# A change to a kernel

A Trainium2 kernel in raw Bass. Each change is traced through the code before it is run; then its result is given, and at the end why.

## The inputs

From the reference program:

~~~python
D_MODEL = 1024
BATCH = 1
SEQ = 512
DEPTH = 1
D_MIX = 2 * D_MODEL
D_CONV = D_MIX // 2
D_LRU = D_MIX - D_CONV
CONV_GROUPS = 8
LRU_HEADS = 8
LRU_HEAD_DIM = D_LRU // LRU_HEADS
CONV_KERNEL = 31
SHORT_CONV = 4
LRU_C = 8.0
D_IN = 3 * D_CONV + 2 * D_LRU
EPS = 1e-6
N_META = 16
GRID_W = 64
Q_BLOCK = 128
ROPE_THETA = 10000.0
MLA_HEADS = 4
Q_LORA = 256
KV_LORA = 128
NOPE_DIM = 128
ROPE_DIM = 64
V_DIM = 128
QK_DIM = NOPE_DIM + ROPE_DIM
GQA_HEADS = 4
GQA_KV_HEADS = 2
GQA_DIM = 128
AXIAL_HALF = GQA_DIM // 2
MLA_WIDTH = MLA_HEADS * V_DIM
GQA_WIDTH = GQA_HEADS * GQA_DIM
MIX_WIDTH = MLA_WIDTH + GQA_WIDTH
IN_SPLITS = (Q_LORA, KV_LORA, ROPE_DIM, GQA_HEADS * GQA_DIM, GQA_KV_HEADS * GQA_DIM, GQA_KV_HEADS * GQA_DIM)
IN_COLS = sum(IN_SPLITS)
IN_OFFSETS = tuple(int(o) for o in np.cumsum(IN_SPLITS)[:-1])
N_EXPERTS = 32
TOP_K = 4
D_FF = D_MODEL
SWIGLU_LIMIT = 7.0
SWIGLU_ALPHA = 1.702
RMS_EPS = 1e-6
LN_EPS = 1e-5
DEEPNORM_ALPHA = (2.0 * DEPTH) ** 0.25
def setup_inputs(seed=0):
    out = dict(first_inputs(seed))
    for name, value in second_inputs(seed + 1).items():
        if name != "x":
            out[name + "_2"] = value
    return out
def setup_inputs(seed=0):
    import zlib
    import numpy as np
    out = dict(_drawn_inputs(seed))
    spreads = {}
    factors = {'dw_b': 4.444,
     'cln_b': 6.888,
     'pw2_b': 3.803,
     'br': 8.0,
     'bi': 4.67,
     'g_q_a_2': 4.67,
     'g_q_gqa_2': 5.606,
     'g_k_gqa_2': 5.089,
     'b_router_2': 3.538,
     'b_gate_up_2': 8.0,
     'b_down_2': 6.41,
     'ln2_b_2': 2.853}
    for name, (base, spread) in spreads.items():
        noise = np.random.default_rng([zlib.crc32(name.encode()), seed]).standard_normal(out[name].shape)
        drawn = base * np.exp(spread * noise) if base else spread * noise
        out[name] = __import__('jax').numpy.asarray(drawn.astype(out[name].dtype))
    for name, factor in factors.items():
        out[name] = (out[name] * factor).astype(out[name].dtype)
    return out
~~~

## The kernel

This version passes the check below. Parts that the changes do not touch are left out, as marked.

~~~python
from contextlib import ExitStack
import math
import concourse.bass as bass
from concourse import mybir
F32 = mybir.dt.float32
F32R = mybir.dt.float32r
I32 = mybir.dt.int32
U32 = mybir.dt.uint32
ALU = mybir.AluOpType
ACT = mybir.ActivationFunctionType
AX = mybir.AxisListType
P = 128
D = 1024
KD = D // P
T = 512
TC = T // P
META = 16
# ... lines 18 to 23 left out
ALPHA = 2.0 ** 0.25
E = 32
TOPK = 4
# ... lines 27 to 30 left out
NONE = 4096.0
ITEMS = 64
BLOCKS = E * 4
# ... lines 34 to 52 left out
TILE = 2048
# ... lines 54 to 68 left out
SLOTS = 6
CHUNKS = 2 * EXPERT_TILES
SPLITS = 4
PAIRS = CHUNKS // 2
LEAD = SPLITS // 2
# ... lines 74 to 77 left out
class Steps:
    def __init__(self, eng, sem):
        self.eng, self.sem, self.n = eng, sem, 0
    def go(self, ins):
        self.n += 1
        ins.then_inc(self.sem, 1)
    def wait(self):
        self.eng.wait_ge(self.sem, self.n)
    def link(self, ins):
        self.go(ins)
        self.wait()
def program(nc, a, out, h1_dram, y_dram):
    slot_rows = nc.dram_tensor("slot_rows", (P * BLOCKS, 2), F32, kind="Internal").ap()
    slot_blocks = slot_rows.rearrange("(p b) w -> p b w", b=BLOCKS)
    with ExitStack() as ctx:
        sems = {}
        def sig(name):
            if name not in sems:
                sems[name] = ctx.enter_context(nc.semaphore(name))
            return sems[name]
        def sb(name, shape, dt=F32):
            return ctx.enter_context(nc.sbuf_tensor(name, shape, dt))
        ps = ctx.enter_context(nc.psum_tensor("ps", [P, 8, 512], F32))
# ... lines 101 to 110 left out
        with nc.sbuf_tensor("arena_head", [P, R_FROM], F32):
            with nc.sbuf_tensor("arena_r", [P, R_TO - R_FROM], F32R) as arena_r:
# ... lines 113 to 122 left out
        def cst(name, lo=0, hi=None, p=P):
            o, n = CONST[name]
            return const[0:p, o + lo:o + (n if hi is None else hi)]
# ... lines 126 to 128 left out
            def take(self, *shape, of=None):
                n = math.prod(shape)
                assert self.at + n <= ARENA, (self.at, n)
                v = arena[:, self.at:self.at + n] if of is None else of[:, self.at - R_FROM:self.at - R_FROM + n]
                self.at += n
                if len(shape) == 2:
                    v = v.rearrange("p (a b) -> p a b", b=shape[1])
                if len(shape) == 3:
                    v = v.rearrange("p (a b c) -> p a b c", b=shape[1], c=shape[2])
                return v
# ... lines 139 to 212 left out
        h1 = h
        h1T = Area(KD * T).take(2, KD, P)
        m3 = Area(0)
        xe = m3.take(D)
        ysb = m3.take(D)
        actv = m3.take(D)
        glu = m3.take(2, T)
        gsig = m3.take(2, T)
        oh = m3.take(TC, P)
        posm = m3.take(TC, E)
        assert m3.at <= AT_H - KD * E
        ext = Area(after_h).take(SLOTS - RING1, TILE)
        m3 = Area(after_h + (SLOTS - RING1) * TILE)
        ln_rows = m3.take(2, D)
        bdown_raw = m3.take(D)
        bdown = m3.take(D, of=arena_r)
        gT = m3.take(T, of=arena_r)
        mk = m3.take(TC * TOPK, E)
        mkt = m3.take(TC * TOPK, E)
        routed = m3.take(TC, E)
        gm4 = m3.take(TC, P)
        gmat = gm4[:, :, 0:E]
        logit = m3.take(TC, E)
        flags = m3.take(E, 3)
        fsum = m3.take(96)
        feq = m3.take(96)
        ftmp = m3.take(96)
        evb = m3.take(2, P)
        elist = m3.take(ITEMS)
# ... lines 242 to 252 stand in the diff
        used = [0]
        def col(name, n=None):
            if name not in cols:
                cols[name] = (used[0], n)
                used[0] += n
                assert used[0] <= 512
            o, n = cols[name]
# ... lines 260 to 262 left out
        x2_ss, unused = col("x2_ss", TC), col("unused", 1)
# ... lines 264 to 268 left out
        o_ss, o_ln, o_rstd = (col(n, 2 * TC) for n in ("o_ss", "o_ln", "o_rstd"))
        ln_ln, ln_rstd = (col(n, TC) for n in ("ln_ln", "ln_rstd"))
        nv0, gsum = col("nv0", TC), col("gsum", TC)
        ev, tv = col("ev", 1), col("tv", 1)
        spare, ln_shift = col("spare", 1), col("ln_shift", TC)
# ... lines 274 to 279 stand in the diff
        row_at = sb("row_at", [P, TC * TOPK], I32)
        bint = sb("bint", [1, ITEMS], I32)
        eint = sb("eint", [1, ITEMS], I32)
        nint = sb("nint", [1, 1], I32)
        def rows_of(t):
            return P if t < TC else META
        BANK_QN = [4 + j for j in range(HM)]
        ONE = cst("one")
        IDENT = cst("ident")
# ... lines 289 to 324 left out
        BIAS_BANK = (4, 5, 6, 2)
        loads_before = [len([n for n in range(N_PHASE1) if n % RING1 == s_]) if s_ < RING1 else 0 for s_ in range(SLOTS)]
        def both_rows(tt, e):
            ident = cst("ident")
            return tt(eo[:], ident[:, bass.ds(e, 1)].to_broadcast([P, P]), ident[:, bass.ds(e + E, 1)].to_broadcast([P, P]),
                      ALU.add).then_inc(sig("eo_ready"), 1)
# ... lines 331 to 372 left out
        def wait_alone(eng, sem, value):
            eng.wait_ge(sig("list_ready"), 1)
            eng.wait_ge(sem, value)
            eng.wait_ge(sig("list_ready"), 2)
        block = ctx.enter_context(nc.Block())
        @block.sync
        def _(sp):
            sp.dma_start(chan[:], a["chan"]).then_inc(sig("chan_in"), 16)
            for k in range(KD):
                sp.dma_start(hT[:, k, :], a["xT"][k * P:(k + 1) * P, :]).then_inc(sig("xT_in"), 16)
            sp.dma_start(const[:], a["const"]).then_inc(sig("const_in"), 16)
            def load(n, dst, src):
                if n >= RING1:
                    sp.wait_ge(*last_use(n - RING1))
                sp.dma_start(dst, src).then_inc(tile_ready[n % RING1], 16)
# ... lines 388 to 402 left out
            for n in range(N_IN2):
                g, kk = n // 2, n % 2
                lo, w = ((0, 448), (448, 512), (960, 512))[g]
                load(T_IN2 + n, tile(T_IN2 + n)[:, 0:4 * w].rearrange("p (k n) -> p k n", k=4),
                     a["w_in_2"][kk * 512:(kk + 1) * 512, lo:lo + w].rearrange("(k p) n -> p k n", p=P))
# ... lines 408 to 413 left out
            def expert_tile(j, e):
                x = ring[:, j % SLOTS, :] if j % SLOTS < RING1 else ext[:, j % SLOTS - RING1, :]
                if j < 8:
                    half, g = j // 4, j % 4
                    src = a["w_gate_up_2"][bass.ds(e, 1), g * 256:(g + 1) * 256, half * D:(half + 1) * D]
                else:
                    src = a["w_down_2"][bass.ds(e, 1), (j - 8) * 256:(j - 7) * 256, :]
                sp.dma_start(x.rearrange("p (k n) -> p k n", k=2), src.rearrange("o (k p) n -> p (o k) n", p=P)).then_inc(tile_ready[j % SLOTS], 16)
            for j in range(EXPERT_TILES):
                if j < RING1:
                    sp.wait_ge(*last_use(max(n for n in range(N_PHASE1) if n % RING1 == j)))
                elif j == RING1:
                    sp.wait_ge(sig("o_used"), TC + 2)
# ... lines 427 to 433 stand in the diff
                for j in range(EXPERT_TILES):
# ... lines 435 to 441 stand in the diff
                sp.wait_ge(sig("out_ready"), t + 1)
                sp.dma_start(out[t * P:(t + 1) * P, :], ybuf[t]).then_inc(sig("out_written"), 16)
            for q in range(2):
                sp.wait_ge(sig("out_ready"), TC + q)
                sp.dma_start(out[T - P:T, q * 512:(q + 1) * 512], ybuf[TC - 1][:, q * 512:(q + 1) * 512]).then_inc(sig("out_written"), 16)
            sp.wait_ge(sig("out_written"), 16 * (TC + 1))
        @block.gpsimd
        def _(pool):
            nc.gpsimd.memset(v[:, :, 0:TAPS - 1], 0.0).then_inc(sig("pads_zero"), 1)
            nc.gpsimd.memset(lxb[:, :, 0:STAPS - 1], 0.0).then_inc(sig("pads_zero"), 1)
            pst = Steps(pool, sig("pool_step"))
            G = nc.gpsimd
            pool.wait_ge(sig("c_act"), 3)
            z_, zz, se = lam_z, rate, nrate
            pst.link(G.tensor_tensor(zz, z_, z_, ALU.mult))
            pst.link(G.memset(se, 1.0 / 21))
            for q in range(19, 0, -2):
                pst.link(G.tensor_tensor(se, se, zz, ALU.mult))
                pst.link(G.tensor_scalar(se, se, 1.0 / q, None, ALU.add))
# ... lines 461 to 464 left out
            G.tensor_scalar(se, zz, -1.0, None, ALU.mult).then_inc(sig("rate"), 1)
            pool.wait_ge(sig("const_in"), 16)
            pool.wait_ge(sig("c_act"), 1)
            for k in range(KD):
                G.tensor_scalar(crep[:, k, :], cst("ones"), c_act[:, k:k + 1], None, ALU.mult).then_inc(sig("crep"), 1)
# ... lines 470 to 472 left out
            pool.wait_ge(sig("slots_made"), 2)
            pool.dma_start(slot_blocks, fill).then_inc(sig("slots_stored"), 16)
            pool.dma_start(slot_s, fill[:, 0, :]).then_inc(sig("slot_s_in"), 16)
            for j in range(KD):
                for q in range(1, FIRST_TAPS[j]):
# ... lines 478 to 481 left out
                    G.tensor_tensor(vc[:, j, :], vc[:, j, :], tap_out[:, at % 4, :], ALU.add).then_inc(sig("tap_added"), 1)
            pool.wait_ge(sig("slots_stored"), 16)
            pool.wait_ge(sig("u_taken"), N_IN)
            pool.dma_start(gate1[:], a["rows"][:, ROWS["gate_b"]:ROWS["gate_b"] + D].partition_broadcast(P)).then_inc(sig("gateb_in"), 16)
            pool.dma_start(x2[:], a["x"].rearrange("(t p) d -> p t d", p=P)).then_inc(sig("xtok_in"), 16)
            pool.wait_ge(sig("pw2_ready"), 2 * N_PW2)
            pool.dma_start(rows1.rearrange("p a b -> p (a b)"),
                           a["rows"][:, ROWS["final_g"]:ROWS["final_g"] + 3 * D].partition_broadcast(P)).then_inc(sig("rows1_in"), 16)
            pool.dma_start(h[0:META, TC, :], a["meta_tokens_2"][:, :]).then_inc(sig("meta_in"), 16)
            def load_rows(dst, name, n, signal):
                pool.dma_start(dst, a["rows"][:, ROWS[name]:ROWS[name] + n].partition_broadcast(P)).then_inc(signal, 16)
# ... lines 493 to 508 left out
            nc.gpsimd.memset(gm4[:, :, 3 * E:], 0.0).then_inc(sig("pads_zero"), 1)
            pool.wait_ge(sig("pads_zero"), 5)
            nc.gpsimd.memset(xe, 0.0).then_inc(sig("pads_zero"), 1)
            for t in range(TC):
                pool.wait_ge(sig("h1_ready"), t + 1)
                pool.dma_start(h1_dram[t * P:(t + 1) * P, :], h1[:, t, :]).then_inc(sig("h1_stored"), 16)
            load_rows(ln_rows[:, 0, :], "ln2_g", D, sig("ln_rows_in"))
            load_rows(ln_rows[:, 1, :], "ln2_b", D, sig("ln_rows_in"))
            pool.wait_ge(sig("pads_zero"), 6)
            pool.wait_ge(sig("h1_stored"), 16 * TC)
# ... lines 519 to 563 stand in the diff
        @block.tensor
        def _(pe):
            mm = nc.tensor.matmul
            def lru_gates(pe, j):
                b = 4 + 2 * (j % 2)
                pe.wait_ge(sig("xs"), j + 1)
# ... lines 570 to 575 left out
            def channel_mean(pe):
                pe.wait_ge(sig("gates_taken"), 16)
                for k in range(KD):
                    pe.wait_ge(sig("conv"), k + 1)
                    i = nc.tensor.matmul(ps[:, 4, :], cst("mean"), vc[:, k, :], start=(k == 0), stop=(k == KD - 1))
# ... lines 581 to 586 left out
            def attention(pe):
                mm = nc.tensor.matmul
                def scores(u):
# ... lines 590 to 594 left out
                    for lo, hi, bb in ((0, T, b), (T, L, b + 1)):
                        dst = ps[:, bb, 0:hi - lo]
# ... lines 597 to 611 left out
                def weigh(u):
# ... lines 613 to 616 left out
                    for c in range(LC):
# ... lines 618 to 622 left out
                        i = mm(ps[:, 6 + u % 2, 0:P], pT[0:r, u % 2, c * P:(c + 1) * P], val, start=(c == 0), stop=(c == LC - 1))
# ... lines 624 to 632 left out
                    if u + 2 < len(UNITS):
                        scores(u + 2)
                    weigh(u)
            def turn_o(t):
                pe.wait_ge(sig("o_norm"), 2 * (t + 1))
# ... lines 638 to 686 stand in the diff
                        w = split[:, w_, c % SPLITS, :]
                        for q in range(2):
                            m = mm(ps[:, banks + q, :], lhs[:, x_, k, :], w[:, q * 512:(q + 1) * 512], start=start, stop=stop)
                        return m
                    def pair(p, banks, lhs, k, start, stop):
                        for n_ in range(2):
                            c = 2 * p + n_
                            pe.wait_ge(sig("hi_ready"), i * CHUNKS + (c + 1))
                            product(c, banks, lhs, k + n_, 0, 0, start and n_ == 0, False)
                            product(c, banks, lhs, k + n_, 1, 0, False, False).then_inc(sig("hi_used"), 1)
                        pe.wait_ge(sig("lo_ready"), i * PAIRS + (LEAD + p + 1))
                        product(2 * p, banks, lhs, k, 0, 1, False, False)
                        product(2 * p + 1, banks, lhs, k + 1, 0, 1, False, stop).then_inc(sig("lo_used"), 1)
# ... lines 700 to 705 stand in the diff
                                    pe.wait_ge(sig("eo_ready"), i + 1)
                                for q in range(2):
                                    mm(ps[:, 2 * half + q, :], eo[:], bgu[:, half * D + q * 512:half * D + (q + 1) * 512], start=False, stop=False)
                            if half == 1 and p == 2:
                                pe.wait_ge(sig("act_ready"), i * 2 + 1)
                                turn(actv[:, 0:512], 6).then_inc(sig("at_ps"), 1)
                            pair(4 * half + p, 2 * half, xTs, 2 * p, p == 0, p == 3)
                    pe.wait_ge(sig("y_ready"), i + 1)
                    for p in range(4):
                        if p == 0:
                            pe.wait_ge(sig("at_lo"), i * 2 + 3)
                        if p == 1:
                            pe.wait_ge(sig("act_ready"), i * 2 + 2)
                            turn(actv[:, 512:1024], 6).then_inc(sig("at_ps"), 1)
                            pe.wait_ge(sig("gathered"), i * 16 + 32)
                            turn(xe[:, 0:512], 7).then_inc(sig("xt_ps"), 1)
                            turn(xe[:, 512:1024], 1).then_inc(sig("xt_ps"), 1)
                        if p == 2:
                            pe.wait_ge(sig("at_lo"), i * 2 + 4)
                        pair(8 + p, 4, aTs, 2 * p, p == 0, p == 3)
            pe.wait_ge(sig("const_in"), 16)
            for kk in range(KD):
                pe.wait_ge(sig("xsq"), kk + 1)
                mm(ps[:, 4, :], cst("mean"), rep[:, kk % 2, :], start=(kk == 0), stop=(kk == KD - 1)).then_inc(sig("xsq_summed"), 1)
# ... lines 730 to 749 left out
            for n in range(N_IN):
                if n >= 2:
                    pe.wait_ge(sig("u_taken"), n - 1)
                dst = [ps[:, 2 * (n % 2) + half, :] for half in range(2)]
# ... lines 754 to 824 left out
            def turn_h(i):
# ... lines 826 to 834 left out
                for k in range(KD):
                    dst = ps[:, b, k * META:(k + 1) * META] if t == TC else ps[:, b + k // 4, (k % 4) * P:(k % 4 + 1) * P]
                    m = nc.tensor.transpose(dst, h[0:r, t, k * P:(k + 1) * P], cst("ident", 0, r, r))
# ... lines 838 to 869 left out
                    i = nc.tensor.transpose(ps[:, 0, j * P:j * P + r], src, cst("ident", 0, r, r))
# ... lines 871 to 877 left out
                    i = nc.tensor.transpose(ps[:, bank, j * P:j * P + r], src[0:r, j * P:(j + 1) * P], cst("ident", 0, r, r))
# ... lines 879 to 926 left out
            def values(t):
# ... lines 928 to 932 left out
                bank = BANK_QN[t] if t < TC else 2
# ... lines 934 to 1010 left out
        def _(act):
# ... lines 1012 to 1266 left out
            def mix_high(i):
# ... lines 1268 to 1273 left out
                dst = split[:, 0, 2 * (n % 2):2 * (n % 2) + 2, :].rearrange("p a b -> p (a b)")
# ... lines 1275 to 1291 left out
            def h1_out(t):
                act.wait_ge(sig("h1T_ps"), t + 1)
                for q in range(2):
                    A(h1T[:, t % 2, 4 * q:4 * q + 4, :], ps[:, OUT_BANK[t] + q, :].rearrange("p (k n) -> p k n", k=4), ACT.Copy).then_inc(sig("h1T"), 1)
# ... lines 1296 to 1317 left out
                mix_high(i)
            h1_rstd(0)
            h1_rstd(1)
            h1_out(0)
            h1_rstd(2)
# ... lines 1323 to 1344 stand in the diff
            with act.Fori(0, n_items) as i:
                def split_high(lo, hi):
                    for c in range(lo, hi):
                        if c % 2 == 0:
                            j = c // 2
                            act.wait_ge(tile_ready[j % SLOTS], i * 32 + 16 * (loads_before[j % SLOTS] + j // SLOTS + 1))
                        act.wait_ge(sig("hi_used"), i * CHUNKS + (c + 1))
                        if c % 2 == 0:
                            act.wait_ge(sig("lo_ready"), i * PAIRS + (c // 2 + 1))
                        A(split[:, 0, c % SPLITS, :], chunk(c), ACT.Copy).then_inc(sig("hi_ready"), 1)
                def sigmoid(half):
                    act.wait_ge(sig("lo_used"), i * PAIRS + (4 * (half + 1) + SPLITS // 2))
                    gu = ps[:, 2 * half:2 * half + 2, :].rearrange("p b (n o) -> p (b n) o", o=2)
                    A(glu[:, half, :], gu[:, :, 0], ACT.Relu, scale=-1.0, bias=top).then_inc(sig("glu_ready"), 1)
                    act.wait_ge(sig("glu_ready"), i * 2 + (half + 1))
                    A(gsig[:, half, :], glu[:, half, :], ACT.Sigmoid, scale=-SWALPHA, bias=sig_top).then_inc(sig("gsig_ready"), 1)
# ... lines 1361 to 1372 left out
                for q in range(2):
                    act.wait_ge(sig("xt_ps"), i * 2 + 3 + q)
# ... lines 1375 to 1386 left out
        def _(dve):
# ... lines 1388 to 1418 left out
            def one_tap(j, bank):
# ... lines 1420 to 1423 left out
                acc = ps[:, 4 + j % 4, :] if in_bank[j] else vc[:, j, :]
                in_bank[j] = bank and (q < TAPS - 1 or j in MERGED)
                dst = ps[:, 4 + j % 4, :] if in_bank[j] else vc[:, j, :]
# ... lines 1427 to 1451 left out
            def weights_low(s):
# ... lines 1453 to 1455 left out
                hi, lo = split_parts(s)
                V.tensor_tensor(lo[:, c_], tile(ring_tile(s))[:, c_], hi[:, c_], ALU.subtract).then_inc(sig("w_lo"), 1)
            def lru_vec(j):
                r, ig, s, al = (lru[:, q, :] for q in range(4))
                dve.wait_ge(sig("logs"), j + 1)
                V.tensor_tensor(r, r, s, ALU.subtract).then_inc(sig("logd"), 1)
# ... lines 1462 to 1471 left out
            for k in range(KD):
                dve.wait_ge(sig("hT_hi"), k + 1)
                V.tensor_tensor(hT_low[k], hT[:, k, :], hT_hi[k], ALU.subtract).then_inc(sig("hT_low"), 1)
            weights_low(-N_INR)
            weights_low(-N_INR + 1)
            V.tensor_scalar(fill_i[:, :, 0], cst("tok", TC - 1, TC).to_broadcast([P, BLOCKS]), float(P), None,
                            ALU.add).then_inc(sig("slots_made"), 1)
# ... lines 1479 to 1669 left out
            def rotate_heads(unit):
# ... lines 1671 to 1683 left out
                cc = tab[0:r, t, 64:128].rearrange("p (o a n) -> p o a n", o=1, a=2).to_broadcast([r, n_, 2, 32])
# ... lines 1685 to 1744 left out
            def mix_low(i):
# ... lines 1746 to 1751 left out
                V.scalar_tensor_tensor(split[:, 1, s_, :].rearrange("p a b -> p (a b)")[:, c_], tile(T_O + n)[:, c_], ch("g_o", 4 * (n // 2) + kk),
                                       split[:, 0, s_, :].rearrange("p a b -> p (a b)")[:, c_], ALU.mult, ALU.subtract).then_inc(sig("w_lo"), 1)
# ... lines 1754 to 1759 left out
            def oT_low(t):
                for q in range(2):
                    dve.wait_ge(sig("oT"), 2 * t + q + 1)
                    V.tensor_tensor(oT[t][:, 1, 4 * q:4 * q + 4, :], ps[:, TURN_BANK[t] + q, :].rearrange("p (k n) -> p k n", k=4),
                                    oT[t][:, 0, 4 * q:4 * q + 4, :], ALU.subtract).then_inc(sig("oT_lo"), 1)
# ... lines 1765 to 1782 left out
            V.tensor_tensor(bgu[E:2 * E, :], bgu_raw[E:2 * E, :], bgu[E:2 * E, :], ALU.subtract).then_inc(sig("bgu_lo"), 1)
            V.tensor_tensor(bdown[2 * E:3 * E, :], bdown_raw[2 * E:3 * E, :], bdown[2 * E:3 * E, :], ALU.subtract).then_inc(sig("bgu_lo"), 1)
            for i in range(12, 16):
                mix_low(i)
            def h1_norm(t):
                dve.wait_ge(sig("o_used"), t + 3)
                for half in range(2):
                    c_ = slice(half * 512, (half + 1) * 512)
                    st.go(V.scalar_tensor_tensor(h1[:, t, c_], h[:, t, c_], ALPHA, ps[:, OUT_BANK[t] + half, :], ALU.mult, ALU.add))
                st.wait()
                for q in range(2):
                    st.go(V.bn_stats(bn_part[:, t, 6 * q:6 * q + 6], h1[:, t, q * 512:(q + 1) * 512]))
                st.wait()
                V.bn_aggr(bn_mv[:, t, :], bn_part[:, t, :]).then_inc(sig("ln1_var"), 1)
                if t == 0:
                    dve.wait_ge(sig("ln_rows_in"), 32)
                dve.wait_ge(sig("ln1_var"), t + 1)
                st.link(V.scalar_tensor_tensor(h1[:, t, :], h1[:, t, :], bn_mv[:, t, 0:1], ln_rows[:, 0, :], ALU.subtract, ALU.mult))
                dve.wait_ge(sig("ln1_rstd"), t + 1)
                V.scalar_tensor_tensor(h1[:, t, :], h1[:, t, :], ln_rstd[:, t:t + 1], ln_rows[:, 1, :], ALU.mult, ALU.add).then_inc(sig("h1_ready"), 1)
            def spread(x, n):
                return x.rearrange("p (m o) -> p m o", o=1).to_broadcast([P, x.shape[1], n])
            def over_k(x, n):
                return x.rearrange("p (t k) e -> p t e k", t=n)
            def choose(t):
                k_ = slice(TOPK * t, TOPK * (t + 1))
                dve.wait_ge(sig("logits_ps"), t + 1)
                st.link(V.tensor_tensor(logit[:, t, :], ps[:, OUT_BANK[t], 0:E], qk_rows[:, 2 * P:2 * P + E], ALU.add))
                st.link(V.max(v8[:, t, :], logit[:, t, :]))
                V.tensor_scalar(nv0[:, t:t + 1], v8[:, t, 0:1], -1.0, None, ALU.mult).then_inc(sig("best"), 1)
                st.link(V.max_index(i8[:, t, :], v8[:, t, :], logit[:, t, :]))
                st.link(V.tensor_copy(if4[:, k_], i8[:, t, 0:TOPK]))
# ... lines 1815 to 1854 stand in the diff
            st.link(V.tensor_tensor(ftmp, feq, cst("over_t"), ALU.mult))
            st.link(V.tensor_reduce(tv, ftmp, AX.X, ALU.add))
# ... lines 1857 to 1906 stand in the diff
                    s_ = slice(2 * p % SPLITS, 2 * p % SPLITS + 2)
                    dve.wait_ge(sig("hi_ready"), i * CHUNKS + (2 * p + 2))
                    dve.wait_ge(sig("lo_used"), i * PAIRS + (p + 1))
                    V.tensor_tensor(split[:, 1, s_, :].rearrange("p a b -> p (a b)"), chunk_pair(p),
                                    split[:, 0, s_, :].rearrange("p a b -> p (a b)"), ALU.subtract).then_inc(sig("lo_ready"), 1)
# ... lines 1912 to 1915 left out
                def gate_part(half):
                    gu = ps[:, 2 * half:2 * half + 2, :].rearrange("p b (n o) -> p (b n) o", o=2)
                    dve.wait_ge(sig("gsig_ready"), i * 2 + (half + 1))
                    V.scalar_tensor_tensor(gsig[:, half, :], gu[:, :, 0], LIMIT, gsig[:, half, :], ALU.min, ALU.mult).then_inc(sig("lin_ready"), 1)
                def activation(half):
                    a_ = actv[:, half * 512:(half + 1) * 512]
                    dve.wait_ge(sig("lin_ready"), i * 2 + (half + 3))
                    V.scalar_tensor_tensor(a_, a_, 1.0, gsig[:, half, :], ALU.add, ALU.mult).then_inc(sig("act_ready"), 1)
# ... lines 1924 to 1947 left out
            def last_stats(t):
# ... lines 1949 to 1951 left out
                st.wait()
# ... lines 1953 to 2007 left out
def kernel(**inputs):
# ... lines 2009 to 2039 left out
    h1_dram = nc.dram_tensor("h1_rows", (T, D), F32, kind="Internal").ap()
# ... lines 2041 to 2045 left out
~~~

## The check

Each version is built for the chip and then run in the instruction-level simulator with its race detector on. The run must end, and the outputs must be finite and agree with the reference within bounds. A version can fail by a data race, a semaphore race, a deadlock, NaN or inf, wrong values, a read of memory that it has not written, or a refusal by the build. The simulator fills memory that was never written with NaN and refuses most reads of bytes that still belong to an earlier tile. The race detector takes semaphore waits and drains, with what follows from them, as order. Queue order serves between TensorE's matmuls and transposes, except in the row-tile case below; on another engine it does not order a compute instruction's write after an earlier compute instruction's read, whatever the distance. It also counts as data races, when nothing orders them, two engines on one PSUM bank and 32-partition quadrant, reads included; two matmuls from different row tiles of one tiling mode into one bank and quadrant; and two Pool instructions in which different Q7 cores both read or both write the same 16 partitions, the cores being counted from each operand's start partition. A wait on an engine's compute instruction covers its earlier compute instructions. Most reads of SBUF or PSUM bytes last written under another tensor's name are refused, padding included.

## Change 1, to the kernel above

~~~diff
--- before.py
+++ after.py
@@ -242,11 +242,12 @@
         tlist = m3.take(ITEMS)
         v8 = m3.take(TC, 8)
         if4 = m3.take(TC * TOPK)
-        place, over = m3.take(TC * TOPK), m3.take(TC * TOPK)
+        place, over, over_x = m3.take(TC * TOPK), m3.take(TC * TOPK), m3.take(TC * TOPK)
         blist = m3.take(ITEMS)
         gates = m3.take(TC, TOPK)
-        cur = m3.take(TC)
-        dcur = m3.take(TC, 2)
+        dcur = m3.take(TC)
+        cum3 = m3.take(E)
+        oh1 = gsig[:, 0, :].rearrange("p (t n) -> p t n", t=TC)
         ybuf = [ext[:, q // 2, (q % 2) * D:(q % 2 + 1) * D] for q in range(TC)]
         bgu_raw = m3.take(2 * D)
         cols = {}
@@ -274,6 +275,7 @@
         top, sig_top, mark = col("top", 1), col("sig_top", 1), col("mark", 2)
         i8 = sb("i8", [P, TC, 8], U32)
         slot_g, slot_s = slots[:, 0:2], slots[:, 2:4]
+        idx_first = sb("idx_first", [P, 2], I32)
         idx_g, idx_s, gate_s = slots[:, 0:1].bitcast(I32), slots[:, 2:3].bitcast(I32), slots[:, 3:4]
         pair_rows = slots[:, 4:36].rearrange("p (j w) -> p j w", w=2)
         pair_rows_i = slots[:, 4:36].bitcast(I32).rearrange("p (j w) -> p j w", w=2)
@@ -427,7 +429,7 @@
                 elif j >= SLOTS:
                     sp.wait_ge(sig("lo_ready"), LEAD + (j - SLOTS + 1))
                 expert_tile(j, 0)
-            sp.wait_ge(sig("list_ready"), 3)
+            sp.wait_ge(sig("list_ready"), 4)
             n_items = sp.value_load(nint[0:1, 0:1], min_val=E, max_val=E + 16)
             with sp.Fori(1, n_items) as i:
                 e = sp.value_load(eint[0:1, bass.ds(i, 1)], min_val=0, max_val=E - 1)
@@ -435,7 +437,7 @@
                     before = (i - 1) if j < SLOTS else i
                     wait_alone(sp, sig("lo_ready"), sp.to_reg(before * PAIRS + (LEAD + (j - SLOTS) % EXPERT_TILES + 1)))
                     expert_tile(j, e)
-            wait_alone(sp, sig("scattered"), n_items * 16 + 16)
+            wait_alone(sp, sig("scattered"), n_items * 16)
             for t in range(TC):
                 sp.dma_start(ybuf[t], y_dram[t * P:(t + 1) * P, :]).then_inc(sig(f"y{t}_in"), 16)
             for t in range(TC - 1):
@@ -519,45 +521,69 @@
             last_token = pool.to_reg(T - 1)
             last_row = pool.to_reg(T + P - 1)
             last_slot = pool.to_reg(P * BLOCKS - 1)
-            def gather():
-                nc.gpsimd.indirect_dma_start(out=xe, out_offset=None, in_=h1_dram, in_offset=bass.IndirectOffsetOnAxis(idx_g, 0),
+            def gather(rows):
+                nc.gpsimd.indirect_dma_start(out=xe, out_offset=None, in_=h1_dram, in_offset=bass.IndirectOffsetOnAxis(rows, 0),
                                              bounds_check=last_token, oob_is_err=False).then_inc(sig("gathered"), 16)
+            def store_pairs(lo, hi):
+                for j in range(lo, hi):
+                    nc.gpsimd.indirect_dma_start(out=slot_rows, out_offset=bass.IndirectOffsetOnAxis(row_at[:, j:j + 1], 0), in_=pair_rows[:, j, :],
+                                                 in_offset=None, bounds_check=last_slot, oob_is_err=True).then_inc(sig("slots_stored"), 16)
             pool.wait_ge(sig("idx0_ready"), 1)
-            gather()
+            gather(idx_first[:, 0:1])
+            pool.wait_ge(sig("oh_ready"), 1)
+            by_k = lambda x: x.rearrange("p (t k) e -> p t k e", t=TC)
+            pst.link(G.tensor_tensor(by_k(mkt), by_k(mk), posm.rearrange("p t (o e) -> p t o e", o=1).to_broadcast([P, TC, TOPK, E]), ALU.mult))
+            for n in (16, 8, 4, 2):
+                pst.link(G.tensor_tensor(mkt[:, :, 0:n], mkt[:, :, 0:n], mkt[:, :, n:2 * n], ALU.add))
+            pst.link(G.tensor_tensor(place, mkt[:, :, 0], mkt[:, :, 1], ALU.add))
+            pst.link(G.tensor_scalar(over, place, float(P), None, ALU.is_ge))
+            for x in (2 * P, 3 * P):
+                pst.link(G.tensor_scalar(over_x, place, float(x), None, ALU.is_ge))
+                pst.link(G.tensor_tensor(over, over, over_x, ALU.add))
+            pst.link(G.tensor_scalar(place, place, float(BLOCKS), None, ALU.mult))
+            pst.link(G.tensor_scalar(over, over, float(1 - P * BLOCKS), None, ALU.mult))
+            pst.link(G.tensor_tensor(place, place, over, ALU.add))
+            pst.link(G.tensor_scalar(over, if4, 4.0, None, ALU.mult))
+            pst.link(G.tensor_tensor(place, place, over, ALU.add))
+            pst.link(G.tensor_copy(row_at[:], place))
+            pool.wait_ge(sig("slots_made"), 3)
+            store_pairs(0, 2)
+            pool.wait_ge(sig("idx0_ready"), 2)
+            pool.wait_ge(sig("xt_ps"), 2)
+            gather(idx_first[:, 1:2])
+            store_pairs(2, TC * TOPK)
             for c in range(TC):
                 pool.wait_ge(sig("acc"), 2 * (c + 1))
                 pool.dma_start(y_dram[c * P:(c + 1) * P, :], h1[:, c, :]).then_inc(sig("y_begun"), 16)
                 if c == 0:
                     pool.dma_start(y_dram[T:T + P, :], h1[:, 0, :]).then_inc(sig("y_begun"), 16)
-            pool.wait_ge(sig("slots_made"), 4)
-            for j in range(TC * TOPK):
-                nc.gpsimd.indirect_dma_start(out=slot_rows, out_offset=bass.IndirectOffsetOnAxis(row_at[:, j:j + 1], 0), in_=pair_rows[:, j, :],
-                                             in_offset=None, bounds_check=last_slot, oob_is_err=True).then_inc(sig("slots_stored"), 16)
             pool.wait_ge(sig("list_ready"), 4)
             n_items = pool.value_load(nint[0:1, 0:1], min_val=E, max_val=E + 16)
             def scatter():
                 nc.gpsimd.indirect_dma_start(out=y_dram, out_offset=bass.IndirectOffsetOnAxis(idx_s, 0), in_=ysb, in_offset=None,
                                              bounds_check=last_row, oob_is_err=True, compute_op=ALU.add).then_inc(sig("scattered"), 16)
             outputs = pool.to_reg(n_items + 1)
+            pool.wait_ge(sig("slots_stored"), 16 * (TC * TOPK + 1))
+            pool.wait_ge(sig("y_ready"), 1)
+            pool.dma_start(slot_s.rearrange("p (o w) -> p o w", o=1), slot_blocks[:, 0:1, :]).then_inc(sig("slot_s_in"), 16)
             pool.wait_ge(sig("y_begun"), 16 * (TC + 1))
-            pool.wait_ge(sig("slots_stored"), 16 * (TC * TOPK + 1))
-            with pool.Fori(1, n_items + 1) as m:
+            with pool.Fori(1, n_items) as m:
                 i = m - 1
                 def load_slots(dst, item, signal):
                     b = pool.value_load(bint[0:1, bass.ds(item, 1)], min_val=0, max_val=BLOCKS - 1)
                     pool.dma_start(dst.rearrange("p (o w) -> p o w", o=1), slot_blocks[:, bass.ds(b, 1), :]).then_inc(signal, 16)
-                wait_alone(pool, sig("gathered"), pool.to_reg(m * 16))
-                load_slots(slot_g, m, sig("slot_g_in"))
-                wait_alone(pool, sig("y_ready"), m)
-                scatter()
-                wait_alone(pool, sig("xt_ps"), pool.to_reg(m * 2))
-                wait_alone(pool, sig("slot_g_in"), pool.to_reg(m * 16))
-                gather()
-                wait_alone(pool, sig("scattered"), pool.to_reg(m * 16))
-                load_slots(slot_s, i, sig("slot_s_in"))
+                wait_alone(pool, sig("gathered"), pool.to_reg(m * 16 + 16))
+                load_slots(slot_g, m + 1, sig("slot_g_in"))
                 wait_alone(pool, sig("hi_used"), pool.to_reg(i * CHUNKS + (SPLITS + 11)))
                 e = pool.value_load(eint[0:1, bass.ds(m, 1)], min_val=0, max_val=E - 1)
                 both_rows(nc.gpsimd.tensor_tensor, e)
+                wait_alone(pool, sig("xt_ps"), pool.to_reg(m * 2 + 2))
+                wait_alone(pool, sig("slot_g_in"), pool.to_reg(m * 16))
+                gather(idx_g)
+                wait_alone(pool, sig("y_ready"), pool.to_reg(m + 1))
+                scatter()
+                wait_alone(pool, sig("scattered"), pool.to_reg(m * 16))
+                load_slots(slot_s, m, sig("slot_s_in"))
             wait_alone(pool, sig("y_ready"), outputs)
             scatter()
             wait_alone(pool, sig("gathered"), n_items * 16 + 16)
@@ -638,49 +664,58 @@
                 for k in range(KD):
                     i = nc.tensor.transpose(ps[:, TURN_BANK[t] + k // 4, (k % 4) * P:(k % 4 + 1) * P], o_tok[:, t, k * P:(k + 1) * P], IDENT)
                 i.then_inc(sig("oT_ps"), 1)
-            def item_index():
+            def item_index(one, bank):
                 for c in range(TC):
-                    i = mm(ps[:, 4, 0:2], oh[:, c, :], dcur[:, c, :], start=(c == 0), stop=(c == TC - 1))
+                    i = mm(ps[:, bank, 0:1], one[:, c, :], dcur[:, c:c + 1], start=(c == 0), stop=(c == TC - 1))
                 i.then_inc(sig("idx_ps"), 1)
             def turn(x, bank):
                 for k in range(4):
                     i = nc.tensor.transpose(ps[:, bank, k * P:(k + 1) * P], x[:, k * P:(k + 1) * P], IDENT)
                 return i
             def experts(pe):
-                for c in range(TC):
-                    pe.wait_ge(sig("masks"), c + 1)
-                    for cc in range(c + 1):
-                        mm(ps[:, 3, c * E:(c + 1) * E], cst("before") if cc == c else cst("ones"), routed[:, cc, :],
-                           start=(cc == 0), stop=(cc == c))
-                for c in range(TC):
-                    i = mm(ps[:, 3, TC * E:(TC + 1) * E], cst("ones"), routed[:, c, :], start=(c == 0), stop=(c == TC - 1))
-                i.then_inc(sig("lists_ps"), 1)
-                pe.wait_ge(sig("oh_ready"), 1)
-                item_index()
-                pe.wait_ge(sig("over_ready"), 2)
-                for q in range(2):
-                    i = mm(ps[:, 3, q * E:(q + 1) * E], evb[0:E, q, :], cst("ident", 0, E, E), start=True, stop=True)
-                i.then_inc(sig("lists_ps"), 1)
+                def running(lo, hi, lhs, cols, start, stop):
+                    return mm(ps[:, 3 if lo < TC else 2, lo % TC * E:(lo % TC + hi - lo) * E], cst(lhs), cols, start=start, stop=stop)
+                every = routed.rearrange("p t e -> p (t e)")
+                pe.wait_ge(sig("masks"), TC)
+                running(0, 3, "before", every[:, 0:3 * E], True, False)
+                running(1, 3, "ones", every[:, 0:2 * E], False, False)
+                running(2, 3, "ones", every[:, 0:E], False, True)
+                running(3, 4, "ones", cum3, True, False)
+                pe.wait_ge(sig("masks"), TC + 1)
+                running(3, 4, "before", routed[:, 3, :], False, True).then_inc(sig("lists_ps"), 1)
+                running(4, 5, "ones", cum3, True, False)
+                running(4, 5, "ones", routed[:, 3, :], False, True).then_inc(sig("lists_ps"), 1)
                 pe.wait_ge(sig("masks"), TC + 2)
                 for c in range(TC):
                     i = nc.tensor.transpose(ps[:, 5, c * P:(c + 1) * P], gm4[:, c, :], IDENT)
-                i.then_inc(sig("lists_ps"), 1)
-                pe.wait_ge(sig("gT"), 2)
-                pe.wait_ge(sig("bgu_lo"), 2)
-                pe.wait_ge(sig("idx0_ready"), 1)
-                for c in range(TC):
+                    if c < 2:
+                        i.then_inc(sig(("hi_used", "lo_used")[c]), (SPLITS, SPLITS // 2)[c])
+                i.then_inc(sig("turned_gates"), 1)
+                pe.wait_ge(sig("oh_ready"), 1)
+                item_index(oh, 7)
+                pe.wait_ge(sig("oh_ready"), 2)
+                item_index(oh1, 1)
+                def shares(c):
                     if c >= 2:
                         pe.wait_ge(sig("acc"), 2 * (c - 1))
                     for q in range(2):
                         mm(ps[:, BIAS_BANK[2 * (c % 2) + q], :], gT[:, c * P:(c + 1) * P], bdown[:, q * 512:(q + 1) * 512],
                            start=True, stop=True).then_inc(sig("bdown_ps"), 1)
+                pe.wait_ge(sig("gT"), 2)
+                pe.wait_ge(sig("bgu_lo"), 2)
+                shares(0)
+                shares(1)
+                pe.wait_ge(sig("over_ready"), 2)
+                for q in range(2):
+                    i = mm(ps[:, 3, q * E:(q + 1) * E], evb[0:E, q, :], cst("ident", 0, E, E), start=True, stop=True)
+                i.then_inc(sig("lists_ps"), 1)
+                pe.wait_ge(sig("idx0_ready"), 2)
                 pe.wait_ge(sig("gathered"), 16)
-                nc.tensor.transpose(ps[:, 7, 0:P], xe[:, 0:P], IDENT).then_inc(sig("hi_used"), SPLITS)
-                nc.tensor.transpose(ps[:, 7, 0:P], xe[:, 0:P], IDENT).then_inc(sig("lo_used"), SPLITS // 2)
                 turn(xe[:, 0:512], 7).then_inc(sig("xt_ps"), 1)
                 turn(xe[:, 512:1024], 1).then_inc(sig("xt_ps"), 1)
-                pe.wait_ge(sig("acc"), 2 * TC)
-                pe.wait_ge(sig("list_ready"), 3)
+                shares(2)
+                shares(3)
+                pe.wait_ge(sig("list_ready"), 1)
                 n_items = pe.value_load(nint[0:1, 0:1], min_val=E, max_val=E + 16)
                 with pe.Fori(0, n_items) as i:
                     def product(c, banks, lhs, k, x_, w_, start, stop):
@@ -700,6 +735,8 @@
                     pe.wait_ge(sig("xt_lo"), i * 2 + 2)
                     for half in range(2):
                         pe.wait_ge(sig("lin_ready"), i * 2 + (half + 1))
+                        if half == 1:
+                            pe.wait_ge(sig("acc"), 2 * TC)
                         for p in range(4):
                             if p == 1:
                                 if half == 0:
@@ -1323,22 +1360,26 @@
             h1_out(1)
             h1_rstd(3)
             h1_out(2)
-            h1_out(3)
-            for t in range(TC):
+            def gate_exp(t):
                 act.wait_ge(sig("best"), t + 1)
                 A(gates[:, t, :], v8[:, t, 0:TOPK], ACT.Exp, bias=nv0[:, t:t + 1], accum_out=gsum[:, t:t + 1]).then_inc(sig("gate_exp"), 1)
-            act.wait_ge(sig("lists_ps"), 3)
+            for t in range(TC - 1):
+                gate_exp(t)
+            h1_out(3)
+            gate_exp(TC - 1)
+            act.wait_ge(sig("gate_exp"), TC)
+            A(unused, ONE, ACT.Sigmoid)
+            act.wait_ge(sig("turned_gates"), 1)
             A(gT, ps[:, 5, :], ACT.Copy).then_inc(sig("gT"), 1)
             def high(x, q, bank, signal):
                 A(x[:, 0, 4 * q:4 * q + 4, :], ps[:, bank, :].rearrange("p (k n) -> p k n", k=4), ACT.Copy).then_inc(signal, 1)
             for q in range(2):
                 act.wait_ge(sig("xt_ps"), q + 1)
                 high(xTs, q, 7 - 6 * q, sig("xt_hi"))
-            act.wait_ge(sig("list_ready"), 3)
-            act.wait_ge(sig("gate_exp"), TC)
-            A(unused, ONE, ACT.Sigmoid)
+            act.wait_ge(sig("list_ready"), 1)
             n_items = act.value_load(nint[0:1, 0:1], min_val=E, max_val=E + 16)
             def output(n):
+                act.wait_ge(sig("acc"), 2 * TC)
                 act.wait_ge(sig("lo_used"), n * PAIRS + SPLITS // 2)
                 act.wait_ge(sig("slot_s_in"), n * 16 + 16)
                 A(ysb, ps[:, 4:6, :].rearrange("p a b -> p (a b)"), ACT.Copy, scale=gate_s[:]).then_inc(sig("y_ready"), 1)
@@ -1815,40 +1856,62 @@
                 st.link(V.tensor_tensor(mk[:, k_, :], cst("iota", 0, E).rearrange("p (o e) -> p o e", o=1).to_broadcast([P, TOPK, E]),
                                         spread(if4[:, k_], E), ALU.is_equal))
                 V.tensor_reduce(routed[:, t:t + 1, :], over_k(mk[:, k_, :], 1), AX.X, ALU.add).then_inc(sig("masks"), 1)
-            for t in range(TC):
-                h1_norm(t)
-            for t in range(TC):
-                choose(t)
-            dve.wait_ge(sig("gate_exp"), TC)
-            st.link(V.reciprocal(gsum, gsum))
-            st.link(V.tensor_tensor(gates, gates, spread(gsum, TOPK), ALU.mult))
-            st.link(V.tensor_tensor(mkt, mk, spread(gates.rearrange("p t k -> p (t k)"), E), ALU.mult))
-            V.tensor_reduce(gmat, over_k(mkt, TC), AX.X, ALU.add).then_inc(sig("masks"), 1)
-            dve.wait_ge(sig("lists_ps"), 1)
-            dve.wait_ge(sig("masks"), TC + 1)
-            st.go(V.tensor_scalar(dcur[:, :, 0], cst("tok"), -NONE, None, ALU.add))
-            st.link(V.scalar_tensor_tensor(posm.rearrange("p t e -> p (t e)"), ps[:, 3, 0:TC * E], 1.0, routed.rearrange("p t e -> p (t e)"), ALU.add, ALU.mult))
-            st.link(V.tensor_scalar(posm, posm, -1.0, None, ALU.add))
-            def slots_of(m, s):
-                s.go(V.tensor_copy(cur.rearrange("p (t o) -> p t o", o=1), posm[:, :, m:m + 1]))
-                s.link(V.tensor_copy(dcur[:, :, 1:2], gm4[:, :, m:m + 1]))
-            def one_hot():
-                V.tensor_tensor(oh, cst("iota").rearrange("p (o e) -> p o e", o=1).to_broadcast([P, TC, P]), spread(cur, P),
-                                ALU.is_equal).then_inc(sig("oh_ready"), 1)
+            def gates_of(lo, hi):
+                n, k_ = hi - lo, slice(TOPK * lo, TOPK * hi)
+                dve.wait_ge(sig("gate_exp"), hi)
+                st.link(V.reciprocal(gsum[:, lo:hi], gsum[:, lo:hi]))
+                st.link(V.tensor_tensor(gates[:, lo:hi, :], gates[:, lo:hi, :], spread(gsum[:, lo:hi], TOPK), ALU.mult))
+                st.link(V.tensor_tensor(mkt[:, k_, :], mk[:, k_, :], spread(gates[:, lo:hi, :].rearrange("p t k -> p (t k)"), E), ALU.mult))
+                st.link(V.tensor_reduce(gmat[:, lo:hi, :], over_k(mkt[:, k_, :], n), AX.X, ALU.add))
+                return V.tensor_copy(gm4[:, lo:hi, E:3 * E].rearrange("p t (o e) -> p t o e", o=2),
+                                     gmat[:, lo:hi, :].rearrange("p t (o e) -> p t o e", o=1).to_broadcast([P, n, 2, E]))
+            def one_hot(dst, expert):
+                V.tensor_tensor(dst, cst("iota").rearrange("p (o e) -> p o e", o=1).to_broadcast([P, TC, P]),
+                                posm[:, :, expert:expert + 1].to_broadcast([P, TC, P]), ALU.is_equal).then_inc(sig("oh_ready"), 1)
             def low(x, q, bank, signal):
                 V.tensor_tensor(x[:, 1, 4 * q:4 * q + 4, :], ps[:, bank, :].rearrange("p (k n) -> p k n", k=4),
                                 x[:, 0, 4 * q:4 * q + 4, :], ALU.subtract).then_inc(signal, 1)
-            slots_of(0, st)
-            one_hot()
+            for t in range(TC):
+                h1_norm(t)
+            for t in range(TC - 1):
+                choose(t)
+            dve.wait_ge(sig("masks"), TC - 1)
+            st.link(V.tensor_tensor(cum3, routed[:, 0, :], routed[:, 1, :], ALU.add))
+            V.tensor_tensor(cum3, cum3, routed[:, 2, :], ALU.add).then_inc(sig("masks"), 1)
+            st.go(gates_of(0, TC - 1))
+            st.go(V.tensor_scalar(dcur, cst("tok"), -NONE, None, ALU.add))
+            st.go(V.tensor_copy(pair_rows_i[:, :, 0].rearrange("p (t k) -> p t k", t=TC), spread(cst("tok"), TOPK)))
             st.go(V.memset(top, LIMIT))
             st.go(V.memset(sig_top, SWALPHA * LIMIT))
+            st.go(V.tensor_copy(elist[:, 0:E], cst("iota", 0, E)))
+            st.go(V.memset(tlist[:, 0:E], 0.0))
+            V.memset(glu[:, 0, 0:1], 0.0).then_inc(sig("lin_ready"), 2)
+            V.memset(glu[:, 1, 0:1], 0.0).then_inc(sig("at_lo"), 2)
+            both_rows(V.tensor_tensor, 0)
+            V.memset(mark[:, 1:2], 0.0).then_inc(sig("lo_ready"), LEAD)
+            st.wait()
+            choose(TC - 1)
+            gates_of(TC - 1, TC).then_inc(sig("masks"), 1)
+            dve.wait_ge(sig("lists_ps"), 1)
+            dve.wait_ge(sig("masks"), TC + 2)
+            st.link(V.scalar_tensor_tensor(posm.rearrange("p t e -> p (t e)"), ps[:, 3, 0:TC * E], 1.0, routed.rearrange("p t e -> p (t e)"), ALU.add, ALU.mult))
+            st.link(V.tensor_scalar(posm, posm, -1.0, None, ALU.add))
+            one_hot(oh, 0)
+            one_hot(oh1, 1)
+            dve.wait_ge(sig("lists_ps"), 2)
             for t in range(3):
-                st.go(V.tensor_scalar(flags[:, :, t], ps[:, 3, TC * E:(TC + 1) * E], float(P * (t + 1)), None, ALU.is_gt))
+                st.go(V.tensor_scalar(flags[:, :, t], ps[:, 2, 0:E], float(P * (t + 1)), None, ALU.is_gt))
+            dve.wait_ge(sig("idx_ps"), 1)
+            V.tensor_scalar(idx_first[:, 0:1], ps[:, 7, 0:1], NONE, None, ALU.add).then_inc(sig("idx0_ready"), 1)
             st.wait()
-            dve.wait_ge(sig("idx_ps"), 1)
-            V.tensor_scalar(idx_g, ps[:, 4, 0:1], NONE, None, ALU.add).then_inc(sig("idx0_ready"), 1)
             fl = flags.rearrange("p e t -> p (e t)")
             st.link(V.tensor_tensor_scan(fsum, cst("ones", 0, 96), fl, 0.0, ALU.mult, ALU.add))
+            V.tensor_scalar(nint[0:1, :], fsum[0:1, 95:96], float(E), None, ALU.add).then_inc(sig("list_ready"), 1)
+            V.tensor_copy(pair_rows[:, :, 1], gates.rearrange("p t k -> p (t k)")).then_inc(sig("slots_made"), 1)
+            dve.wait_ge(sig("gT"), 1)
+            V.tensor_tensor(gT[E:2 * E, :], ps[E:2 * E, 5, :], gT[E:2 * E, :], ALU.subtract).then_inc(sig("gT"), 1)
+            dve.wait_ge(sig("idx_ps"), 2)
+            V.tensor_scalar(idx_first[:, 1:2], ps[:, 1, 0:1], NONE, None, ALU.add).then_inc(sig("idx0_ready"), 1)
             st.link(V.scalar_tensor_tensor(feq, fsum, cst("part1"), fl, ALU.is_equal, ALU.mult))
             st.link(V.tensor_tensor(ftmp, feq, cst("over_e"), ALU.mult))
             st.link(V.tensor_reduce(ev, ftmp, AX.X, ALU.add))
@@ -1857,50 +1920,31 @@
             st.link(V.tensor_scalar(tv, tv, NONE, None, ALU.add))
             for q, x in enumerate((ev, tv)):
                 V.tensor_scalar(evb[:, q, :], cst("ones"), x, None, ALU.mult).then_inc(sig("over_ready"), 1)
-            V.tensor_copy(gm4[:, :, E:3 * E].rearrange("p t (o e) -> p t o e", o=2),
-                          gmat.rearrange("p t (o e) -> p t o e", o=1).to_broadcast([P, TC, 2, E])).then_inc(sig("masks"), 1)
-            st.go(V.tensor_copy(elist[:, 0:E], cst("iota", 0, E)))
-            st.go(V.memset(tlist[:, 0:E], 0.0))
-            dve.wait_ge(sig("lists_ps"), 2)
+            def begin_rows(lo, hi):
+                for n in range(lo, hi):
+                    c, q = n // 2, n % 2
+                    dve.wait_ge(sig("bdown_ps"), n + 1)
+                    x = h1[:, c, q * 512:(q + 1) * 512]
+                    V.scalar_tensor_tensor(x, x, ALPHA, ps[:, BIAS_BANK[2 * (c % 2) + q], :], ALU.mult, ALU.add).then_inc(sig("acc"), 1)
+            dve.wait_ge(sig("h1_stored"), 16 * TC)
+            begin_rows(0, 4)
+            dve.wait_ge(sig("lists_ps"), 3)
+            dve.wait_ge(sig("list_ready"), 1)
             st.go(V.tensor_copy(elist[:, E:2 * E], ps[:, 3, 0:E]))
             V.tensor_copy(tlist[:, E:2 * E], ps[:, 3, E:2 * E]).then_inc(sig("list_ready"), 1)
             st.wait()
             V.tensor_copy(eint[0:1, :], elist[0:1, :]).then_inc(sig("list_ready"), 1)
-            V.tensor_scalar(nint[0:1, :], fsum[0:1, 95:96], float(E), None, ALU.add).then_inc(sig("list_ready"), 1)
-            dve.wait_ge(sig("list_ready"), 1)
+            dve.wait_ge(sig("list_ready"), 2)
             st.link(V.tensor_scalar(blist, tlist, 1.0 / P, None, ALU.mult))
             st.link(V.scalar_tensor_tensor(blist, elist, 4.0, blist, ALU.mult, ALU.add))
             V.tensor_copy(bint[0:1, :], blist[0:1, :]).then_inc(sig("list_ready"), 1)
-            by_k = lambda x: x.rearrange("p (t k) e -> p t k e", t=TC)
-            st.link(V.tensor_tensor(by_k(mkt), by_k(mk), posm.rearrange("p t (o e) -> p t o e", o=1).to_broadcast([P, TC, TOPK, E]), ALU.mult))
-            st.link(V.tensor_reduce(place, mkt, AX.X, ALU.add))
-            st.link(V.tensor_scalar(over, place, float(P), None, ALU.is_ge))
-            for x in (2 * P, 3 * P):
-                st.link(V.scalar_tensor_tensor(over, place, float(x), over, ALU.is_ge, ALU.add))
-            st.link(V.scalar_tensor_tensor(place, if4, 4.0 / BLOCKS, place, ALU.mult, ALU.add))
-            st.link(V.tensor_scalar(place, place, float(BLOCKS), None, ALU.mult))
-            V.scalar_tensor_tensor(row_at[:], over, float(1 - P * BLOCKS), place, ALU.mult, ALU.add).then_inc(sig("slots_made"), 1)
-            st.go(V.tensor_copy(pair_rows_i[:, :, 0].rearrange("p (t k) -> p t k", t=TC), spread(cst("tok"), TOPK)))
-            st.wait()
-            V.tensor_copy(pair_rows[:, :, 1], gates.rearrange("p t k -> p (t k)")).then_inc(sig("slots_made"), 1)
-            dve.wait_ge(sig("gT"), 1)
-            V.tensor_tensor(gT[E:2 * E, :], ps[E:2 * E, 5, :], gT[E:2 * E, :], ALU.subtract).then_inc(sig("gT"), 1)
-            dve.wait_ge(sig("h1_stored"), 16 * TC)
-            for c in range(TC):
-                for q in range(2):
-                    dve.wait_ge(sig("bdown_ps"), 2 * c + q + 1)
-                    x = h1[:, c, q * 512:(q + 1) * 512]
-                    V.scalar_tensor_tensor(x, x, ALPHA, ps[:, BIAS_BANK[2 * (c % 2) + q], :], ALU.mult, ALU.add).then_inc(sig("acc"), 1)
-            dve.wait_ge(sig("list_ready"), 3)
-            V.memset(glu[:, 0, 0:1], 0.0).then_inc(sig("lin_ready"), 2)
-            V.memset(glu[:, 1, 0:1], 0.0).then_inc(sig("at_lo"), 2)
-            both_rows(V.tensor_tensor, 0)
-            V.memset(mark[:, 1:2], 0.0).then_inc(sig("lo_ready"), LEAD)
             for q in range(2):
                 dve.wait_ge(sig("xt_hi"), q + 1)
                 low(xTs, q, 7 - 6 * q, sig("xt_lo"))
+            begin_rows(4, 2 * TC)
             dve.wait_ge(sig("lin_ready"), 2)
             dve.wait_ge(sig("at_lo"), 2)
+            dve.wait_ge(sig("list_ready"), 1)
             n_items = dve.value_load(nint[0:1, 0:1], min_val=E, max_val=E + 16)
             with dve.Fori(0, n_items) as i:
                 def split_low(p):
~~~

### Trace

1. Hunks in order.
- Areas: `over_x` (16) and `cum3` (E) come in, `dcur` shrinks to TC, `cur` goes. `oh1` is a view of `gsig[:, 0, :]`. `idx_first` [P,2] I32 is new.
- SP: waits `list_ready` 4, then `scattered` `n_items * 16`.
- Pool: slot addresses computed here, two gathers before the loop, slot stores moved up, loop `Fori(1, n_items)` reordered.
- PE: prefix sums in banks 3 and 2, gate turn in 5 carrying the first `hi_used`/`lo_used`, indices in 7 and 1, shares split, `acc` wait before half 1.
- ACT: `gate_exp` moved, `turned_gates`, `list_ready` 1, `acc` wait in `output`.
- DVE: gates in two parts, early memsets, `nint` first, `begin_rows` split.

2. Do the prefix sums remain right? `running(0, 3, "before", ..., True, False)` starts columns 0:96 of bank 3. `running(1, 3, "ones", every[:, 0:2 * E])` adds r0 to chunk 1 and r1 to chunk 2; `running(2, 3, ...)` adds r0 to chunk 2. Then `running(3, 4, "ones", cum3, True, False)` clears the bank's written-bits but not its data, as the Trainium skill on PSUM states; chunks 0 to 2 get no further adds. Chunk 3 is cum3 plus before·r3. The total goes to `ps[:, 2, 0:E]`, since 4 % 4 = 0. Only the third matmul of the first group has stop=True, while its first two cover more columns; the same page says `last_mm` has no observable effect. The values match the old ones.

3. Counts of `masks`: choose(0..2) give 3, cum3 gives 4, choose(3) gives 5, `gates_of(3,4)` gives 6. PE waits 4, 5, 6 in that order. cum3 is linked after its first add. The DVE wait `TC + 2` holds. The first `gates_of` covers rows 0:12 of `mkt` and the second 12:16, so no write meets an earlier unfinished read. Gates 0 to 2 need `gate_exp` 3, which ACT issues before `h1_out(3)`; no cycle appears.

4. Does `oh1` overwrite live data? `h1T` starts at KD*T = 4096. `xe, ysb, actv, glu` fill 0..4096, so gsig slot 0 lies on h1T slot 0, while oh and posm lie on slot 1. DVE writes them after choose(3), whose `logits_ps` 4 follows the PE reads of h1T. ACT later writes gsig after `lo_used` 6, which PE gives after `item_index(oh1, 1)`. The early `glu` memset is at 3072..4096, outside h1T. Older owners there are partly left out; `h1_norm(3)` has waited `o_used` 6.

5. PSUM banks. PE writes bank 3 at masks 4 while DVE may read `OUT_BANK[3]`; that constant is left out, but the old code wrote bank 3 from masks 1, with choose(1..3) pending, so that overlap is a subset of the old one. Bank 2 is first written after masks 5, when all logits are read. DVE reads bank 3 for posm while PE works in 2, 5, 7 and 1. Flags read bank 2 before `gT` 2, and shares(1) writes it only after `gT` 2. Bank 5 is read by ACT (`gT` 1), then DVE (`gT` 2), then written by shares(0). Banks 7 and 1 are turned into only after `idx0_ready` 2.

6. Shares(2) and (3) now come after the first x turn. They need acc 2 and 4, supplied by `begin_rows(0, 4)`. ACT's `output(0)` could read banks 4 and 5 too soon, as `lo_used` is 2 early; `act.wait_ge(sig("acc"), 2 * TC)` orders it after both the shares and their DVE reads. Banks 2, 3 and 6 in half 1 are covered by PE's wait for acc 8. DVE reads bank 3 for the lists before `begin_rows(4, 8)`, so this covers it as well.

7. Startup cycle? DVE needs lists_ps 3 and bdown_ps 4, which PE gives before lists_ps 3; PE needs over_ready 2, which DVE gives before `begin_rows`. Then PE waits gathered 16, from the Pool gather on idx0_ready 1. DVE `low` waits xt_hi, then PE needs acc 2 and 4, already given. Pool needs xt_ps 2 before its stores, then acc 2..8. It closes.

8. Lists. `list_ready`: nint 1, tlist 2, eint 3, bint 4. ACT, PE and DVE read only nint after 1; SP and Pool wait 4. All increments are on DVE in order. `wait_alone` asks 1 and 2, already past. `blist` waits 2, and `elist` is covered by `st.wait()`.

9. Pool addresses: mkt = mk·pos folded 32→16→8→4→2, then columns 0 and 1 are added. place = 128·pos + over·(1−16384) + 4e, equal to the old form and below 2^24 in size. Every operation is linked; all operands are SBUF, each core on its own partitions. `oh_ready` 1 covers mk, if4, posm and the DVE use of mkt. `by_k` is defined before use. The DVE copy into `pair_rows[:, :, 1]` makes `slots_made` 3, and the earlier row column has been waited. Whether every ALU form is taken on Pool is not spelled out by the Trainium skill; is_ge is the new one.

10. Loop, m=1: gathered 32 (two pre-gathers), load slot_g for item 2, hi_used 4+11, eo for item 1, xt_ps 4, slot_g_in 16, gather → 48, y_ready 2, scatter, scattered 16, load slot_s for item 1 → slot_s_in 48. PE item 0 wants gathered 32 and item 1 wants 48; both are available without item 1 advancing. ACT `output(1)` needs slot_s_in 32, given by the pre-loop load of block 0; `output(2)` needs 48, after scatter 1, which protects ysb. `output(0)` is the unused first output, no longer scattered.

11. Middle, m=10: gathered 176 = 2 + 9 gathers, correct. y_ready 11 is output(10), item 9; slot_s holds item 9. Last, m = n−1: slot_g for index n, as far as the old loop; scatters n−1. The tail waits y_ready n+1, giving scatter n, and SP waits 16n. Gathers total n+1, matching the final wait. slot_s_in reaches 16(n+1), the need of output(n).

12. The pre-loop slot_s load overwrites gate_s; `y_ready` 1 precedes it, and `slots_stored` 17·16 precedes the read of slot_rows. `y_begun` comes before the first scatter.

13. Indices: dcur = tok−4096, so an empty slot yields 4096 and is skipped by the bounds check; xe is zero or stale but finite there. Item 1 is expert 1 because elist starts with iota. idx_first columns are written separately and read separately.

14. Space: the arena grows by 40 words (160 bytes); the limit is left out, so no sum is possible.

15. Weighing: no hazard or miscount was found. Residual risks are Pool's is_ge, the partial stop flags and the arena limit. The riskiest new access is ACT's early read of banks 4 and 5, closed by `act.wait_ge(sig("acc"), 2 * TC)`. The forecast is a pass.

Verdict before the run: it passes the check (chance of passing: 77 in 100).

### Result

The version passed the check. It also gave the right result on a Trainium2 chip.

## Why change 1 passed

A near version failed with a data race:

~~~text
PsumBankConflict: PSUM bank conflict (core 0): Activation READ(ps) and the earlier PE WRITE(ps) both use PSUM bank 4, partitions 0-31, and nothing orders them: the earlier instruction is PE instruction #2643 and engine Activation is only synchronized with PE instructions through #2642.
Prior Instruction I-3967 :  PE Matmult wait:S[acc]>=2 out=[dt.float32@ps_set+2048:[[4096, 128], [1, 512]]] in=[dt.float32r@arena_r_set+19488:[[25504, 128], [1, 512]], dt.float32r@arena_r_set+20768:[[25504, 128], [1, 128]]] start_tensor_calc=True stop_tensor_calc=True tile_size=(128, 128) tile_position=(0, 0)  update:S[bdown_ps]++1
[cut]
~~~

From that version to this one:

~~~diff
--- before.py
+++ after.py
@@ -1380,4 +1380,5 @@
             n_items = act.value_load(nint[0:1, 0:1], min_val=E, max_val=E + 16)
             def output(n):
+                act.wait_ge(sig("acc"), 2 * TC)
                 act.wait_ge(sig("lo_used"), n * PAIRS + SPLITS // 2)
                 act.wait_ge(sig("slot_s_in"), n * 16 + 16)
~~~

The place most easily broken is ACT's first read of banks 4 and 5, `A(ysb, ps[:, 4:6, :]...)` in `output(0)`. Its wait on `lo_used` asks only for 2, and those 2 now come from a transpose in the gate turn, before any share matmul. `shares(2)` writes banks 4 and 5 after the first x turn. In the kernel before the change, the transpose giving `lo_used` stood after all the shares, so that wait ordered ACT after those writes.

Now `act.wait_ge(sig("acc"), 2 * TC)` does it. DVE's eighth `acc` follows `bdown_ps` 8, so every share is written and read by then.

The near version differs only in lacking that line. Its message names PE instruction #2643, waiting `acc>=2`, output at offset 2048 in `ps` with 4096 elements per partition. That is bank 4, the first matmul of `shares(2)`. ACT is ordered only through #2642, likely the last transpose behind `xt_ps` 2. The message does not print the ACT line. The one added line stands in `output`, directly before the waits of its read of banks 4 and 5, and of these calls only `output(0)` is satisfied by the `lo_used` credit of 2, so the read is that of `output(0)`. The deciding rule, from the check's statement and the Trainium skill's PSUM page, is that two engines on one bank and quadrant need an order, whatever the columns.

The trace in hindsight. The forecast was right. Step 6 decided it: it found that `lo_used` is 2 early and named the `acc` wait. The near run confirms that need.
Step 7 is false in "Pool needs xt_ps 2 before its stores": `store_pairs(0, 2)` precedes that wait, and only the 14 stores of `store_pairs(2, TC * TOPK)` follow it. Its conclusion stands. Step 5 is loose in "while PE works in 2, 5, 7 and 1": PE's work in banks 7 and 1 waits for `oh_ready`, which DVE gives only after the posm read of bank 3, so only 2 and 5 can overlap that read. This too leaves its conclusion standing.
The recount agrees elsewhere: n+1 gathers, n scatters, `slot_s_in` 16(n+1), arena growth 40 words.
Step 5's "subset" rested on the left-out `OUT_BANK`, and step 14 on a left-out limit. The pass settles the arena space, `is_ge` on Pool and the stop flags for this version.

To carry over. When an initial semaphore credit is moved ahead of work that it used to follow, check each wait that this credit satisfies, and find what now orders its reader after the PSUM writes left behind.
